# A change to a kernel

A Trainium2 kernel in Tile. Each change is traced through the code before it is run; then its result is given, and at the end why.

## The inputs

From the reference program:

~~~python
D_MODEL = 1024
BATCH = 1
SEQ = 512
DEPTH = 2
GRID_W = 64
CTX_LEN = 256
N_MIXERS = 3
EPS = 1e-6
N_HEADS = 16
N_KV_HEADS = 4
HEAD_DIM = D_MODEL // N_HEADS
Q_PER_KV = N_HEADS // N_KV_HEADS
QKV_DIM = (N_HEADS + 2 * N_KV_HEADS) * HEAD_DIM
ROPE_THETA = 10000.0
Q_BLOCK = 128
POOL_WINDOWS = (2, 4, 8, 16)
POOL_GROUP = D_MODEL // len(POOL_WINDOWS)
SSM_D_INNER = 2 * D_MODEL
SSM_HEAD_DIM = 64
SSM_HEADS = SSM_D_INNER // SSM_HEAD_DIM
SSM_GROUPS = 4
SSM_HPG = SSM_HEADS // SSM_GROUPS
SSM_STATE = 128
SSM_CONV = 4
SSM_CHUNK = 128
SSM_GN = SSM_GROUPS * SSM_STATE
SSM_CONV_DIM = SSM_D_INNER + 2 * SSM_GN
SSM_IN_DIM = SSM_D_INNER + SSM_CONV_DIM + 2 * SSM_HEADS
DT_MIN = 0.001
DT_MAX = 0.1
MOE_GROUPS = 4
MOE_EXPERTS_PER_GROUP = 8
MOE_EXPERTS = MOE_GROUPS * MOE_EXPERTS_PER_GROUP
MOE_TOPK = 2
MOE_HIDDEN = 512
MOE_BLOCK = 256
N_ATTN_LAYERS = (DEPTH + 2) // N_MIXERS
N_POOL_LAYERS = (DEPTH + 1) // N_MIXERS
N_SSM_LAYERS = DEPTH // N_MIXERS
~~~

The reference program's inputs, by name, type and shape:

~~~text
x: float32 [1, 512, 1024]
c: float32 [1, 1024]
ctx: float32 [1, 256, 1024]
c_ctx: float32 [1024]
w_ada: float32 [2, 1024, 6144]
b_ada: float32 [2, 6144]
norm_mix_g: float32 [2, 1024]
norm_ffn_g: float32 [2, 1024]
final_norm_g: float32 [1024]
attn_w_qkv: float32 [1, 1024, 1536]
attn_w_o: float32 [1, 1024, 1024]
attn_q_norm_g: float32 [1, 64]
attn_k_norm_g: float32 [1, 64]
pool_w: float32 [1, 4, 256, 256]
pool_scale: float32 [1, 1024]
ssm_w_in: float32 [0, 1024, 5184]
ssm_conv_w: float32 [0, 4, 3072]
ssm_conv_b: float32 [0, 3072]
ssm_dt_bias: float32 [0, 2, 32]
ssm_a_log: float32 [0, 2, 32]
ssm_d: float32 [0, 2, 32]
ssm_norm_g: float32 [0, 2048]
ssm_w_out: float32 [0, 2048, 1024]
moe_w_router_group: float32 [2, 1024, 4]
moe_w_router_expert: float32 [2, 1024, 32]
moe_w_gate_up: float32 [2, 32, 1024, 1024]
moe_w_down: float32 [2, 32, 512, 1024]
~~~

## The kernel

This version passes the check below. Parts that the changes do not touch are left out, as marked.

~~~python
from collections import deque
from contextlib import ExitStack
import numpy as np
import concourse.bass as bass
import concourse.tile as tile
from concourse import bacc, mybir
from concourse.bass import ds
from concourse.bass_utils import run_bass_kernel_spmd
F32 = mybir.dt.float32
F32R = mybir.dt.float32r
BF16 = mybir.dt.bfloat16
I32 = mybir.dt.int32
# ... lines 13 to 16 left out
D = 1024
KD = D // 128
SEQ = 512
NT = SEQ // 128
# ... lines 21 to 23 left out
HD = 64
# ... lines 25 to 39 left out
RING = 12
# ... lines 41 to 54 left out
def make_consts():
    c = np.zeros((128, NCONST), np.float32)
# ... lines 57 to 80 left out
class Stream:
# ... lines 82 to 86 left out
    def add(self, src, shape, key=None):
        self.todo.append((src, shape, key))
    def fill(self, limit=None):
        if limit is not None:
            self.limit = limit
        while self.todo and self.out < self.limit:
            src, shape, key = self.todo.popleft()
            t = self.pool.tile(shape, F32, tag="s8", name="wt")
            for z, part in enumerate(src if isinstance(src, list) else [src]):
                self.nc.sync.dma_start(t[:, z] if isinstance(src, list) else t, part)
            self.ready.append((key, t))
            self.out += 1
    def get(self, *key):
        while True:
# ... lines 101 to 104 left out
            self.fill(max(self.limit, self.out + 1))
    def done(self, n=1):
        self.out -= n
        self.fill()
# ... lines 109 to 112 left out
def by_two(z):
    return z.rearrange("p (q s k) -> p q k s", s=128, k=2)
def in_two(z):
    return z.rearrange("p (q k s) -> p q k s", s=128, k=2)
class Banks:
    def __init__(self, pool, bufs, names=None):
        self.pool, self.bufs, self.names = pool, bufs, names or {}
    def tile(self, shape, dt, tag=None, name=None, bufs=None):
        tag = self.names.get(tag, tag)
        return self.pool.tile(shape, dt, tag=tag, name=name, bufs=self.bufs[tag])
class Fixed:
    def __init__(self, banks):
        self.tiles = {t: [banks.tile([128, 512], F32, tag=t, name="f" + t) for _ in range(n)] for t, n in banks.bufs.items()}
        self.n = dict.fromkeys(self.tiles, 0)
    def tile(self, shape, dt, tag=None, name=None, bufs=None):
        self.n[tag] += 1
        return self.tiles[tag][self.n[tag] % len(self.tiles[tag])]
class Kernel:
    def __init__(self, tc, a, out, stop=None):
        self.tc, self.nc, self.a, self.out, self.stop = tc, tc.nc, a, out, stop
    def build(self):
        tc, nc, a = self.tc, self.nc, self.a
        with ExitStack() as es:
# ... lines 136 to 144 left out
            self.plan_stream()
            with ExitStack() as sa:
                self.attention_layer(sa)
            with ExitStack() as sm:
                self.mp = pool(sm, "moe", 1)
                self.pm = Banks(pool(sm, "psmoe", 1, space=PSUM),
                                {"g": 1, "u": 1, "t": 1, "y": 2, "ga": 1, "c": 2}, {"tr": "y", "lg": "ga"})
                self.bank = lambda tag: self.pm.tile([128, 512], F32, tag=tag, name="pb")
# ... lines 153 to 166 stand in the diff
    def load_x(self):
        self.xt = [self.big([128, 2, D], F32, "x") for _ in range(2)]
        for j in range(NT):
            self.nc.sync.dma_start(self.x(j), self.a["x"][j * 128:(j + 1) * 128])
    def x(self, j):
        return self.xt[j // 2][:, j % 2]
    def load_consts(self):
        nc, a, cp = self.nc, self.a, self.cp
# ... lines 175 to 180 left out
        self.xc = self.big([128, NC_, D], F32, "xc")
# ... lines 182 to 188 left out
        self.tri_b = cp.tile([128, 128], BF16, name="tri_b")
        self.ones_b = cp.tile([128, 128], BF16, name="ones_b")
        nc.vector.memset(self.ones_b, 1.0)
# ... lines 192 to 198 left out
    def gate_biases(self, i, queue):
        for h, m in enumerate((2, 5)):
            queue.dma_start(self.gates[64 * h:64 * h + 64].rearrange("(j c) n -> j c n", c=32)[:, 0],
                              self.a["b_ada"][i, m * D:(m + 1) * D].rearrange("(j n) -> j n", j=2))
# ... lines 203 to 205 left out
    def plan_stream(self):
        a = self.a
        st = self.st = Stream(self.nc, self.s8)
        def ada(i, b, ks=range(KD)):
            for k in ks:
                st.add(a["w_ada"][i][k * 128:(k + 1) * 128, b * 2048:(b + 1) * 2048], [128, 2048], ("ada", i, b, k))
        def qkv(n):
            for h in range(2):
                st.add(a["attn_w_qkv"][h * 512:(h + 1) * 512, n * 512:(n + 1) * 512].rearrange("(k p) n -> p k n", p=128),
# ... lines 215 to 222 left out
        def out(n, h):
            st.add(a["attn_w_o"][:, 4 * h:4 * h + 4, n * 512:(n + 1) * 512], [128, 4, 512], ("out", n, h))
# ... lines 225 to 232 left out
        def up(i, p):
            if p in ENDS:
                for k in range(KD):
                    st.add([rows2(a["moe_w_gate_up"][i, e], k // 2)[:, k % 2] for e in (2 * p, 2 * p + 1)], [128, 2, D])
                return
            for q in range(4):
                for e in (2 * p, 2 * p + 1):
                    st.add(rows2(a["moe_w_gate_up"][i, e], q), [128, 2, D])
        def down(i, p):
            if p == NPAIR - 1:
                for h in range(2):
                    for q in range(2):
                        st.add([rows2(a["moe_w_down"][i, e], q)[:, :, h * 512:(h + 1) * 512] for e in (2 * p, 2 * p + 1)],
                               [128, 2, 2, 512])
                return
            for q in range(2):
                for e in (2 * p, 2 * p + 1):
                    st.add(rows2(a["moe_w_down"][i, e], q), [128, 2, D])
# ... lines 251 to 270 left out
    def ada_part(self):
        nc = self.nc
        k, j = divmod(self.ada_k, 4)
        if j == 0:
            self.ada_w = self.st.get("ada", *self.ada_ib, k)
        nc.tensor.matmul(self.ada_ps[32 * j:32 * j + 32], self.cond[:, k], self.ada_w[:, j * 512:(j + 1) * 512],
                         start=(k == 0), stop=(k == KD - 1), tile_position=(0, 32 * j))
        if j == 3:
            self.st.done()
# ... lines 280 to 283 left out
    def ada_sums(self, i, b, other=()):
        nc = self.nc
        acc = self.big([128, 2048], F32, "acc")
        self.acc.append(acc)
        for k in range(KD):
            w = self.st.get("ada", i, b, k)
            for j in range(4):
                q = slice(j * 512, (j + 1) * 512)
                if k in other:
                    nc.scalar.activation(w[:, q] if k else acc[:, q], w[:, q], AF.Copy, scale=self.cond[:, k, 0:1])
# ... lines 294 to 299 left out
                if j == 3:
                    self.st.done()
                yield
    def ada_sums2(self, i, b):
        nc = self.nc
        acc = self.big([128, 2048], F32, "acc")
        self.acc.append(acc)
        for k in range(KD):
            w = self.st.get("ada", i, b, k)
            u, v = slice(0, ADA_CUT), slice(ADA_CUT, 2048)
            if k:
                nc.vector.scalar_tensor_tensor(acc[:, u], w[:, u], self.cond[:, k, 0:1], acc[:, u], op0=ALU.mult, op1=ALU.add)
                nc.scalar.activation(w[:, v], w[:, v], AF.Copy, scale=self.cond[:, k, 0:1])
                nc.gpsimd.tensor_tensor(acc[:, v], acc[:, v], w[:, v], op=ALU.add)
            else:
                nc.vector.tensor_scalar(acc[:, u], w[:, u], self.cond[:, k, 0:1], None, op0=ALU.mult)
                nc.scalar.activation(acc[:, v], w[:, v], AF.Copy, scale=self.cond[:, k, 0:1])
            self.st.done()
# ... lines 318 to 328 left out
    def ada_some(self, n):
        for _ in range(n):
            k = next(self.ada, None)
            if k is None:
# ... lines 333 to 343 left out
    def ada_place(self, i, b, rows, tag="tr", no_dve=False):
        nc = self.nc
        eng = nc.gpsimd if no_dve else nc.vector
        if b:
            q = slice(64 * (b - 1), 64 * b)
# ... lines 349 to 389 left out
    def rstd_of(self, ss, n, d, name, fill=None):
# ... lines 391 to 414 left out
    def big(self, shape, dt, name):
        return self.s8.tile(shape, dt, tag="s8", name=name)
    def split(self, w, hi, lo, eng=None):
        self.nc.scalar.activation(hi, w, AF.Copy)
        (eng or self.nc.vector).tensor_tensor(lo, w, hi.bitcast(F32), op=ALU.subtract)
# ... lines 420 to 451 left out
    def project(self, s1):
        nc, a, st, pool, sm, ps, ps3 = self.nc, self.a, self.st, self.pool, self.sm, self.ps, self.ps3
# ... lines 454 to 468 left out
        st.limit = 3
# ... lines 470 to 484 left out
        def scale(js, n, eng, r):
# ... lines 486 to 490 left out
        js = (4, 5)
# ... lines 492 to 509 left out
        def h_make(cond, k):
            tg = f"q{k % 3 + 1}"
            h32 = tp.tile([128, 512], F32, tag=tg, bufs=2, name="h32")
            if cond == 0:
# ... lines 514 to 516 left out
                hi, lo = (hT[z, k // 4][:, k % 4] for z in range(2))
            else:
                hi, lo = (hT[z, 2][:, k:k + 2].rearrange("p k t -> p (k t)") for z in range(2))
# ... lines 520 to 530 left out
        js = range(NT)
# ... lines 532 to 535 left out
        for part in range(2):
# ... lines 537 to 580 left out
        def parted(ch, j, q3, q2, eng=nc.vector):
            if q2 is not None:
                q = q3 if eng is nc.vector else rest[:, 128:128 + 8 * HD].rearrange("p (h d) -> p h d", d=HD)
                eng.tensor_tensor(q, q3, q2, op=ALU.add)
                q3 = q
            hl = ap.tile([128, 8, 2, HD], F32R, name="hl")
            if eng is nc.gpsimd:
                eng.tensor_copy(hl[:, :, 0], q3)
                eng.tensor_tensor(hl[:, :, 1], q3, hl[:, :, 0].bitcast(F32), op=ALU.subtract)
            elif ch < 2:
                self.split(q3, hl[:, :, 0], hl[:, :, 1])
            else:
                self.split(q3[:, :, None, :].to_broadcast([128, NKV, 2, HD]), hl[:, :NKV], hl[:, NKV:])
            return ch, j, hl
# ... lines 595 to 610 left out
        later = []
# ... lines 612 to 628 left out
        def others(n, work):
            def meanwhile():
                if n - 2 in P2:
                    P3[n - 2] = parted(*P2.pop(n - 2))
# ... lines 633 to 661 left out
        N = len(seq)
# ... lines 663 to 665 left out
        hl = parted(*P2.pop(N - 1), nc.gpsimd)
        self.last = lambda: (place(*hl), placed())
        nc.scalar.activation(sm.tile([128, 1], F32, name="warm", bufs=1), self.ones[:, 0:1], AF.Exp)
        self.ada_some(ADA_FIRST)
    def attend(self):
        nc, st, sm, ps, ps3 = self.nc, self.st, self.sm, self.ps, self.ps3
# ... lines 672 to 674 left out
        def scores(n):
            kp, qt, gp, kvl = steps[n]
            P[n] = self.pp.tile([128, 2, NKEY], F32, name="P")
            for g in range(2):
                s = S[n, g] = ps3.tile([128, 1024], F32, tag="S", name="S")
                for n0, n1 in ((0, 512), (512, NKEY)):
                    for part in range(2):
                        nc.tensor.matmul(s[:, n0:n1], self.qT[kp][kvl][:, 2 * gp + g, qt * 128:(qt + 1) * 128],
                                         self.kT[2 * kp + part][:, kvl, n0:n1], start=(part == 0), stop=(part == 1))
# ... lines 684 to 692 left out
        def turn(n, c2):
            if c2 == 0:
                pT[n] = self.big([128, NK, 256], F32, "pT")
# ... lines 696 to 701 left out
        def values(n, cs):
# ... lines 703 to 710 left out
            if gp == 1 and cs[-1] == NK - 1:
                over.append(n // 4)
        def divided(q):
            kp, qt = divmod(q, NT)
            hl = self.ohl[kp, qt // 2][:, :, :, qt % 2 * 128:(qt % 2 + 1) * 128]
            t = R.pop(q)
            nc.vector.tensor_tensor(t[:, 0], o.pop(q), t[:, 1], op=ALU.mult)
            self.split(t[:, 0].rearrange("p (g t) -> p g t", g=4), hl[:, 0], hl[:, 1], nc.gpsimd)
        def inverse(q):
            s = total.pop(q)
            nc.vector.reciprocal(s, s)
            t = self.ap.tile([128, 2, 512], F32, tag="hl", name="on") if q < 7 else self.pp.tile([128, 2, NKEY], F32, name="P")[:, :, :512]
            nc.gpsimd.tensor_copy(t[:, 0].rearrange("p (g e d) -> p g e d", g=4, e=2), s[:, :, :, None].to_broadcast([128, 4, 2, HD]))
# ... lines 724 to 731 left out
        def half_square(j):
            o = self.ap.tile([128, 2, 512], F32, tag="hl", name="ot")
            nc.scalar.activation(o[:, 0], self.x(j)[:, :512], AF.Square, accum_out=self.ssh[0][:, j:j + 1])
        N = len(steps)
        sums = self.ada_sums2(0, 2), self.ada_sums2(1, 0), self.ada_sums(1, 1, (1,))
        out = {}
        for n in range(N + 3):
            if n < N:
                if n % 8 == 0:
                    self.ohl[n // 16, n // 8 % 2] = self.big([128, 2, 4, SEQ // 2], F32R, "ohl")
# ... lines 742 to 744 left out
            if 0 < n <= N:
                d = [turn(n - 1, c2) for c2 in range(2)]
                nc.scalar.activation(*d[0], AF.Copy)
# ... lines 748 to 769 left out
            if N - 9 < n < N:
                st.limit = 2
# ... lines 772 to 798 left out
        st.fill(8)
# ... lines 800 to 802 left out
    def norm_attended(self):
        nc, st, sm, mp, pm, w2 = self.nc, self.st, self.sm, self.mp, self.pm, self.w2
        self.norm_begin()
        self.route_begin()
        r, t = [], {}
        n = 0
        def turn(j, h):
# ... lines 810 to 813 left out
            t[j, h] = mp.tile([128, 512], F32, tag="scat" if n % 3 else "aT", name="xT", bufs=2 if n % 3 else 1)
            n += 1
            nc.scalar.copy(t[j, h], p)
        def add(j, p):
            sl = slice(512, 1024)
            u = mp.tile([128, 512], F32, name="act")
            nc.vector.tensor_mul(u, p, self.gw[:, 0, sl])
            nc.vector.tensor_tensor(self.x(j)[:, sl], self.x(j)[:, sl], u, op=ALU.add)
            u = mp.tile([128, 512], F32, name="act")
            nc.scalar.activation(u, self.x(j)[:, sl], AF.Square, accum_out=self.ssh[1][:, j:j + 1])
        def norm(j, fill=None):
            ss = sm.tile([128, 1], F32, name="ss1")
# ... lines 826 to 844 stand in the diff
            p = pm.tile([128, 512], F32, tag="gu"[j % 2], name="po")
            cut = 4 if j == 1 else 3
            product(j, range(cut), p)
            if j:
                turn(j - 1, 1)
                for h in range(2):
                    self.logits(j - 1, h, t.pop((j - 1, h)))
            turn(j, 0)
            if j:
                hl[j - 1] = self.norm_high(j - 1, r[j - 1])
                self.add_shift(j - 1, r[j - 1])
            if j > 1:
                self.choose(slice(0, 2) if j == 2 else slice(2, 3))
            product(j, range(cut, KD), p)
            add(j, p)
            if j == 1:
                st.fill(10)
            if j < NT - 1:
                norm(j, (lambda: low(j - 1, 0)) if j else None)
                if j:
                    low(j - 1, 1)
            for _ in range(ADA_LAST[3 + j]):
                next(self.sums)
        st.fill(12)
        self.fw = self.gw
        self.row_spread(1, self.fw[:, 0])
        self.rank(range(3))
        self.logits(3, 0, t.pop((3, 0)))
        zeros(4, "c")
        zeros(6, "c")
        turn(3, 1)
        for z in range(2):
            self.one_hot_tile(OH, 0, z)
        norm(3, lambda: low(2, 0))
        gather(4, range(2))
        self.logits(3, 1, t.pop((3, 1)))
        hl[3] = self.norm_high(3, r[3])
        low(2, 1)
        self.one_hot_tile(OH, 0, 2)
        self.add_shift(3, r[3])
        self.choose(slice(3, 4))
        zeros(0, "g")
        zeros(2, "u")
        for k in (6, 0, 2):
            gather(k, range(2))
        for k in (4, 6, 0, 2):
            gather(k, range(2, 3))
        low(3, 0)
        self.rank(range(3, 4))
        self.one_hot_tile(OH, 0, 3)
        self.fullest_of()
        place = self.ada_total(1, 1, True)
        low(3, 1)
        self.spread_two()
        xe = self.big([128, KD, 256], F32, "xe")
        for k in range(0, KD, 2):
            gather(k, range(3, 4), (0,))
# ... lines 902 to 908 stand in the diff
            place()
            yield
        return xe, later()
    def bank(self, tag):
        return self.ps3.tile([128, 512], F32, tag=tag, name="pb")
    def prepare_out(self):
        self.gw = self.big([128, 2, D], F32, "gw")
        self.row_spread(0, self.gw[:, 0])
        self.nc.sync.dma_start(self.gw[:, 1, :NWR], self.a["w_router"][0])
    def row_spread(self, n, to):
        self.nc.sync.dma_start(to, bass.AP(tensor=self.row.tensor, offset=self.row.offset + n * D, ap=[[0, 128], [1, D]]))
# ... lines 920 to 925 left out
    def out_add(self, n, j, p):
        nc = self.nc
        sl = slice(n * 512, (n + 1) * 512)
        t = self.ap.tile([128, 2, 512], F32, tag="hl", name="ot")[:, 0]
        nc.vector.tensor_mul(t, p, self.gw[:, 0, sl])
        nc.vector.tensor_tensor(self.x(j)[:, sl], self.x(j)[:, sl], t, op=ALU.add)
    def router(self, i, dst):
# ... lines 933 to 936 left out
        for k in range(KD):
            nc.tensor.matmul(p[:, :128], B[:, k:k + 1].to_broadcast([128, 128]), self.wr(k), start=(k == 0), stop=(k == KD - 1))
# ... lines 939 to 949 left out
        nc.vector.tensor_tensor(w, w, A[:, :, None].to_broadcast([128, KD, NG + NE]), op=ALU.mult)
    def norm_begin(self):
        self.parts = [[], []]
        self.L = self.sm.tile([128, NT, NG + NE], F32, name="L", bufs=1)
        self.lg = self.bank("lg")
    def norm_high(self, j, r):
        if j % 2 == 0:
            for z in range(2):
                self.parts[z].append(self.big([128, 2, D], F32R, "xnp"))
        hi, lo = (self.parts[z][j // 2][:, j % 2] for z in range(2))
        self.nc.scalar.activation(in_two(hi), by_two(self.x(j)), AF.Copy, scale=r)
        return hi, lo
# ... lines 962 to 976 stand in the diff
            nc.tensor.matmul(self.lg[:, j * 128:(j + 1) * 128], t[:, k * 128:(k + 1) * 128], self.wr(4 * h + k), start=(h + k == 0),
                             stop=(h == 1 and k == 3))
    def add_shift(self, j, r):
        self.nc.vector.scalar_tensor_tensor(self.L[:, j], self.lg[:, j * 128:j * 128 + NG + NE], r, self.bw, op0=ALU.mult,
                                            op1=ALU.add)
    def route_begin(self):
        mp = self.mp
        t = lambda shape, name, dt=F32: mp.tile([128] + shape, dt, name="r_" + name)
        self.m4 = t([NT], "m4")
        self.og, self.both, self.le = t([NT, NG], "og"), t([NT, EPG, NG], "both"), t([NT, EPG], "le")
        self.best = t([NT], "best")
        self.top = [t([NT], f"v{c}") for c in range(2)]
        self.oh8 = [t([NT, EPG], f"oh8{c}") for c in range(2)]
        self.two, self.M = t([NT, EPG], "two"), t([NT, NE], "M", BF16)
        self.oh = [t([NT, NE], f"oh{c}") for c in range(2)]
        self.rk = t([NT, NE], "rk")
        self.fullest = t([1], "fullest", I32)
        self.pr = self.pm.tile([128, 512], F32, tag="t", name="pr")
    def choose(self, js):
        v = self.nc.vector
        n = js.stop - js.start
        b = lambda z, m: z.unsqueeze(len(z.shape)).to_broadcast(list(z.shape) + [m])
        L, og, both, le = self.L[:, js], self.og[:, js], self.both[:, js], self.le[:, js]
        def first(oh, src, best, order, m):
            if n != 2:
                for j in range(n):
                    v.scalar_tensor_tensor(oh[:, j], src[:, j], best[:, j:j + 1], order, op0=ALU.is_ge, op1=ALU.mult)
            else:
                v.tensor_tensor(oh, src, b(best, m), op=ALU.is_ge)
                v.tensor_tensor(oh, oh, order[:, None, :].to_broadcast([128, n, m]), op=ALU.mult)
            s = self.best[:, js]
            v.tensor_reduce(s, oh, axis=AX, op=ALU.max)
            v.tensor_tensor(oh, oh, b(s, m), op=ALU.is_equal)
        G = L[:, :, 0:NG]
        v.tensor_reduce(self.m4[:, js], G, axis=AX, op=ALU.max)
        first(og, G, self.m4[:, js], self.w4, NG)
        v.tensor_tensor(both.rearrange("p j e g -> p j g e"), L[:, :, NG:].rearrange("p j (g e) -> p j g e", g=NG), b(og, EPG),
                        op=ALU.mult)
        v.tensor_reduce(le, both, axis=AX, op=ALU.add)
        for c in range(2):
            top, oh8 = self.top[c][:, js], self.oh8[c][:, js]
            v.tensor_reduce(top, le, axis=AX, op=ALU.max)
            first(oh8, le, top, self.w8, EPG)
            if c == 0:
                v.scalar_tensor_tensor(le, oh8, -BIG, le, op0=ALU.mult, op1=ALU.add)
        two = self.two[:, js]
        v.tensor_add(two, self.oh8[0][:, js], self.oh8[1][:, js])
        self.spread(self.M, two, js)
    def spread(self, to, of, js):
        n = js.stop - js.start
        self.nc.vector.tensor_tensor(to[:, js].rearrange("p j (g e) -> p j g e", g=NG),
                                     of[:, :, None, :].to_broadcast([128, n, NG, EPG]),
                                     self.og[:, js].unsqueeze(3).to_broadcast([128, n, NG, EPG]), op=ALU.mult)
    def rank(self, js):
        nc, pr = self.nc, self.pr
        for j in js:
            for z in range(j + 1):
                nc.tensor.matmul(pr[:, j * NE:(j + 1) * NE], self.tri_b if z == j else self.ones_b, self.M[:, z],
                                 start=(z == 0), stop=(z == j))
        q = slice(js.start, js.stop)
        flat = lambda z: z.rearrange("p a b -> p (a b)")
        nc.vector.scalar_tensor_tensor(flat(self.rk[:, q]), pr[:, js.start * NE:js.stop * NE], 1.0, flat(self.M[:, q]), op0=ALU.add,
                                       op1=ALU.mult)
    def fullest_of(self):
        nc, pr = self.nc, self.pr
        for z in range(NT):
            nc.tensor.matmul(pr[:, NT * NE:(NT + 1) * NE], self.ones_b, self.M[:, z], start=(z == 0), stop=(z == NT - 1))
        nc.vector.tensor_reduce(self.fullest, pr[:, NT * NE:(NT + 1) * NE], axis=AX, op=ALU.max)
# ... lines 1045 to 1056 stand in the diff
        G, top = self.L[:, :, 0:NG], self.top
        pg = t([NT, NG], "pg")
        v.tensor_tensor(pg, G, self.m4[:, :, None].to_broadcast([128, NT, NG]), op=ALU.subtract)
        nc.scalar.activation(pg, pg, AF.Exp)
        gate = t([NT], "gate")
        v.tensor_reduce(gate, pg, axis=AX, op=ALU.add)
        v.reciprocal(gate, gate)
        e2 = t([NT], "e2")
# ... lines 1065 to 1074 left out
        v.tensor_tensor(whl[:, 1], w, whl[:, 0].bitcast(F32), op=ALU.subtract)
        return whl
    def slots(self):
        nc, mp, pm, v = self.nc, self.mp, self.pm, self.nc.vector
        t = lambda shape, name, dt=F32: mp.tile([128] + shape, dt, name="r_" + name)
        b = lambda z, n: z.unsqueeze(len(z.shape)).to_broadcast(list(z.shape) + [n])
        oh, rk, whl = self.oh, self.rk, self.shares()
        yield
        pw = pm.tile([128, 512], F32, tag="c", name="pw")
        tmp = t([NT, NE], "tmp")
        for c in range(2):
# ... lines 1086 to 1088 left out
            ro = mp.tile([128, NT, 128], F32R, tag="scat", name="ro", bufs=2)
            rhs = t([NT, 3, NE], "rhs", F32R)
            v.tensor_tensor(ro.rearrange("p j (e s) -> p j e s", e=2), self.iota[:, None, None, :CAP].to_broadcast([128, NT, 2, CAP]),
                            rc[:, :, None, None].to_broadcast([128, NT, 2, CAP]), op=ALU.is_equal)
# ... lines 1093 to 1101 left out
        for e in range(2):
            q = slice(64 * e, 64 * e + 64)
            v.tensor_copy(self.sinv[q], sl[q, 0, e::2])
            v.tensor_tensor(self.sw[q], sl[q, 1, e::2], sl[q, 2, e::2], op=ALU.add)
    def gather(self, i, k, OH, n, xe):
        nc, pm = self.nc, self.pm
        p = pm.tile([128, 512], F32, tag="t" if k % 2 else "ga", name="pga")
        z = 0
        for j in range(NT):
            for part in range(2):
                nc.tensor.matmul(p[:, :n], self.parts[part][j // 2][:, j % 2, k * 128:(k + 1) * 128], OH[:, j], start=(z == 0),
# ... lines 1113 to 1118 stand in the diff
        if k % 2:
            nc.vector.tensor_scalar(xe, p, A[:, k:k + 1], B[:, k:k + 1], op0=ALU.mult, op1=ALU.add)
        else:
            nc.scalar.activation(xe, p, AF.Identity, bias=B[:, k:k + 1], scale=A[:, k:k + 1])
    def up(self, xe, off, weights, after=lambda k: None):
        nc, mp, pm = self.nc, self.mp, self.pm
        pg = pm.tile([128, 512], F32, tag="g", name="pgate")
        pu = pm.tile([128, 512], F32, tag="u", name="pup")
        for k in range(KD):
            w = weights(k)
            for h, p in enumerate((pg, pu)):
                for e in range(2):
                    nc.tensor.matmul(p[64 * e:64 * e + 64], xe(k)[:, off + 64 * e:off + 64 * e + 64],
                                     w[e][:, h * 512:(h + 1) * 512], start=(k == 0), stop=(k == KD - 1), tile_position=(0, 64 * e))
            after(k)
        act = mp.tile([128, 512], F32, name="act")
        nc.scalar.activation(in_two(act), by_two(pg), AF.Silu)
        nc.vector.tensor_tensor(in_two(act), in_two(act), by_two(pu), op=ALU.mult)
        return act
    def turn_act(self, act):
        nc, mp, pm = self.nc, self.mp, self.pm
        pt = pm.tile([128, 512], F32, tag="g", name="paT")
        for j in range(4):
            nc.tensor.transpose(pt[:, j * 128:(j + 1) * 128], act[:, j * 128:(j + 1) * 128], self.ident)
        aT = mp.tile([128, 4, 128], F32, name="aT")
        nc.scalar.activation(aT.rearrange("p a b -> p (a b)"), pt, AF.Copy)
        return aT
    def down(self, aT, weights, w, gf, after=lambda k: None):
        nc, mp, pm = self.nc, self.mp, self.pm
        py = [pm.tile([128, 512], F32, tag="y", name="py") for _ in range(2)]
# ... lines 1149 to 1155 left out
        y = self.big([128, 2, D], F32R, "y")
# ... lines 1157 to 1159 left out
        for h in range(2):
            nc.vector.tensor_tensor(y[h][:, 1], py[h], y[h][:, 0].bitcast(F32), op=ALU.subtract)
        return y
    def gated(self, py, w, gf, h, y):
        nc = self.nc
        nc.vector.scalar_tensor_tensor(py, py, w, gf[:, h * 512:(h + 1) * 512], op0=ALU.mult, op1=ALU.mult)
        nc.scalar.activation(y[:, 0], py, AF.Copy)
    def scatter(self, inv):
        P = self.mp.tile([128, SEQ], F32R, name="scat", bufs=2)
        self.nc.vector.tensor_scalar(P, self.iota, inv, None, op0=ALU.is_equal)
        return P
    def combine(self, P, y, h, tags=("c",)):
        nc, pm = self.nc, self.pm
        def unit(j):
            p = pm.tile([128, 512], F32, tag=tags[j % len(tags)], name="pc")
            for part in range(2):
                nc.tensor.matmul(p, P[:, j * 128:(j + 1) * 128], y[:, part], start=(part == 0), stop=(part == 1))
# ... lines 1177 to 1179 left out
    def last_down(self, aT, w, gf, inv, after):
        nc, mp, pm, st = self.nc, self.mp, self.pm, self.st
        ss = [self.sm.tile([128, NT], F32, name=f"sq{h}") for h in range(2)]
        P = self.scatter(inv)
        py = [pm.tile([128, 512], F32, tag="y", name="py") for _ in range(2)]
        y = [self.big([128, 2, 512], F32R, "y") for _ in range(2)]
        def products(h, q):
            wd = st.get()
# ... lines 1188 to 1191 left out
            st.done()
        def parted(h):
            self.gated(py[h], w, gf, h, y[h])
            nc.vector.tensor_tensor(y[h][:, 1], py[h], y[h][:, 0].bitcast(F32), op=ALU.subtract)
        def added(h, then=None):
            ps = [pm.tile([128, 512], F32, tag=t, name="pc") for t in ("c", "g", "c", "u")]
            for part in range(2):
                for j in range(NT):
                    nc.tensor.matmul(ps[j], P[:, j * 128:(j + 1) * 128], y[h][:, part], start=(part == 0), stop=(part == 1))
            for j in range(NT):
                xs = self.x(j)[:, h * 512:(h + 1) * 512]
                nc.vector.tensor_add(xs, xs, ps[j])
                nc.scalar.activation(mp.tile([128, 512], F32, name="act"), xs, AF.Square, accum_out=ss[h][:, j:j + 1])
                if then:
                    then(j)
        products(0, 0)
        products(0, 1)
        parted(0)
# ... lines 1210 to 1213 left out
        parted(1)
        nc.vector.tensor_scalar(ss[0], ss[0], 1.0 / D, EPS, op0=ALU.mult, op1=ALU.add)
        r = [self.sm.tile([128, 2], F32, name=f"nr{z}") for z in range(2)]
        steps = [self.rstd_steps(r[z], ss[1][:, 2 * z:2 * z + 2], ss[0][:, 2 * z:2 * z + 2], f"n{z}") for z in range(2)]
        def then(j):
            if j == 2:
                next(steps[0])
        added(1, then)
        def norms():
# ... lines 1223 to 1229 left out
        return norms()
    def overflow(self, i, gf):
        nc, tc, mp, a = self.nc, self.tc, self.mp, self.a
        rko = mp.tile([128, NT, NE], F32, name="r_tmp")
        banks, self.pm = self.pm, Fixed(self.pm)
        pm = self.pm
        wts = self.big([128, 2, D], F32, "wo")
        nc.vector.tensor_copy(rko, self.rk)
        n = nc.values_load(self.fullest[0:1, 0:1], min_val=0, max_val=SEQ, skip_runtime_bounds_check_because="a count of tokens")
        with tc.For_i(CAP, n, CAP):
            nc.vector.tensor_scalar(rko, rko, -float(CAP), None, op0=ALU.add)
            whl = self.shares()
            with tc.For_i(0, NPAIR, 1) as p:
                rp = mp.tile([128, NT, 2], F32, name="rp")
                nc.vector.tensor_copy(rp, rko[:, :, ds(2 * p, 2)])
                wp = mp.tile([128, NT, 8], F32R, name="wp")
                tw = mp.tile([128, 2, NT, 2], F32, name="tw")
                for z in range(2):
                    for c in range(2):
                        nc.vector.tensor_tensor(tw[:, c], self.oh[c][:, :, ds(2 * p, 2)],
                                                whl[:, z, c].bitcast(F32)[:, :, None].to_broadcast([128, NT, 2]), op=ALU.mult)
                    nc.vector.tensor_tensor(wp[:, :, 2 * z:2 * z + 2], tw[:, 0], tw[:, 1], op=ALU.add)
                nc.vector.tensor_copy(wp[:, :, 4:8], self.tcol[:, :, None].to_broadcast([128, NT, 4]))
                OH = mp.tile([128, NT, 128], F32R, tag="scat", name="OHo", bufs=2)
                for j in range(NT):
                    nc.vector.tensor_tensor(OH[:, j].rearrange("p (e s) -> p e s", e=2),
                                            self.iota[:, None, 0:CAP].to_broadcast([128, 2, CAP]),
                                            rp[:, j, :, None].to_broadcast([128, 2, CAP]), op=ALU.is_equal)
                pw = pm.tile([128, 512], F32, tag="t", name="pwo")
                for j in range(NT):
                    nc.tensor.matmul(pw[:, 0:8], OH[:, j], wp[:, j], start=(j == 0), stop=(j == NT - 1))
                s = mp.tile([128, 8], F32, name="so")
                nc.vector.tensor_copy(s, pw[:, 0:8])
                w = mp.tile([128, 1], F32, name="wo")
                for e in range(2):
                    q = slice(64 * e, 64 * e + 64)
                    nc.vector.tensor_tensor(w[q], s[q, e:e + 1], s[q, 2 + e:3 + e], op=ALU.add)
                xe = self.fw[:, 1].rearrange("p (k n) -> p k n", k=KD)
                for k in range(KD):
                    self.gather(i, k, OH, 128, xe[:, k])
                def load(name, k):
                    q = slice(k // 2 * 256, (k // 2 + 1) * 256)
                    nc.sync.dma_start(wts, a[name][i, ds(2 * p, 2), q].rearrange("e (p k) n -> p e k n", k=2)[:, :, k % 2])
                    return wts[:, 0], wts[:, 1]
                act = self.up(lambda k: xe[:, k], 0, lambda k: load("moe_w_gate_up", k))
# ... lines 1275 to 1277 left out
                    for unit in self.combine(P, y[h], h):
                        unit()
        self.pm = banks
    def one_hot_tile(self, OH, g, j):
        self.nc.vector.tensor_tensor(OH[:, j].rearrange("p (e s) -> p e s", e=4),
                                     self.iota[:, None, 0:CAP].to_broadcast([128, 4, CAP]),
                                     self.rk[:, j, 4 * g:4 * g + 4, None].to_broadcast([128, 4, CAP]), op=ALU.is_equal)
    def one_hot(self, g):
        OH = self.mp.tile([128, NT, 256], F32R, name="OH")
# ... lines 1287 to 1296 stand in the diff
            self.gather(i, k, OH[g], 256, xe[g][:, k])
        self.overflow(i, gf)
        early = self.slots()
        st.fill(RING + 2)
        hold, comb = {}, []
        def up_weights(p, k):
            if p in ENDS:
                t = st.get()
                return t[:, 0], t[:, 1]
            if k % 2 == 0:
                hold[0] = [st.get(), st.get()]
            return hold[0][0][:, k % 2], hold[0][1][:, k % 2]
        def down_weights(k):
            if k % 2 == 0:
                hold[0] = [st.get(), st.get()]
            return hold[0][0][:, k % 2], hold[0][1][:, k % 2]
        def used(p, k):
            if p == 0:
                next(early, None)
                if k in (4, 6):
                    next(later, None)
            if p in ENDS:
# ... lines 1319 to 1326 stand in the diff
            if p % 2 == 0 and p + 2 < NPAIR:
                OH[g + 1] = self.one_hot(g + 1)
            act = self.up(lambda k: xe[g][:, k], p % 2 * 128, lambda k: up_weights(p, k), after=lambda k: used(p, k))
            for _ in early:
                pass
            turns = [lambda k=k: gather(g + 1, k) for k in range(p % 2 * 4, p % 2 * 4 + 4)] if g + 1 < NPAIR // 2 else []
            for n in range(3):
                for unit in comb[2 * n:2 * n + 2]:
# ... lines 1335 to 1343 left out
            if p in (NPAIR - 3, NPAIR - 2):
                next(late, None)
            w, inv = self.sw[:, p:p + 1], self.sinv[:, p:p + 1]
            if p == NPAIR - 1:
                nc.scalar.activation(self.sm.tile([128, 1], F32, name="warm", bufs=1), self.rk[:, 0, 0:1], AF.Sqrt)
                return self.last_down(aT, w, gf, inv, then)
            y = self.down(aT, down_weights, w, gf, lambda k: k % 2 and st.done(2))
            P = self.scatter(inv)
            comb = [unit for h in range(2) for unit in self.combine(P, y[h], h)]
    def prepare_pool(self):
        nc, a = self.nc, self.a
        gw = self.gw = self.big([128, 2, D], F32, "gw")
        pw = self.pw = self.big([128, 8, 256], F32, "pw")
        nc.sync.dma_start(gw[:, 1, :NWR], a["w_router"][1])
        self.row_load("pool_scale", lambda h: gw[32 * h:32 * h + 1, 0, :512])
        nc.sync.dma_start(pw, a["pool_w"].rearrange("g (k p) n -> p (g k) n", p=128))
        yield
        for h in range(2):
            row = self.gates[32 * h:32 * h + 1]
            nc.gpsimd.tensor_tensor(row, row, gw[32 * h:32 * h + 1, 0, :512], op=ALU.mult)
        self.row_bcast(self.bank, 2, gw[:, 0])
        for g in range(4):
            nc.gpsimd.tensor_tensor(pw[:, 2 * g:2 * g + 2], pw[:, 2 * g:2 * g + 2],
                                    gw[:, 0, None, g * 256:(g + 1) * 256].to_broadcast([128, 2, 256]), op=ALU.mult)
    def scaled(self, norms, outs):
        nc = self.nc
        engs = nc.vector, None, nc.vector, nc.gpsimd
        for j, r in norms:
            if engs[j] is None:
                nc.scalar.activation(outs[j], self.x(j), AF.Copy, scale=r)
            else:
                engs[j].tensor_scalar(outs[j], self.x(j), r, 0.0, op0=ALU.mult, op1=ALU.add)
    def pool_layer(self, norms):
        nc, mp, pm, st, sm, pw = self.nc, self.mp, self.pm, self.st, self.sm, self.pw
        xn = [self.big([128, 2, D], F32, "xn") for _ in range(2)]
        xnj = [xn[j // 2][:, j % 2] for j in range(NT)]
        self.ada_begin(pm, 1, 2, "ga")
# ... lines 1381 to 1384 left out
        self.scaled(norms, xnj)
        PAD = 16
        A, B = self.AB[1, 1, 0], self.AB[1, 0, 0]
        def turned(k):
            ab = self.big([128, 3, SEQ + 2 * PAD], F32, "pab")
# ... lines 1390 to 1392 left out
            p = pm.tile([128, 512], F32, tag=("y", "c")[k // 2 % 2], name="pt")
            for j in range(NT):
                nc.tensor.transpose(p[:, j * 128:(j + 1) * 128], xnj[j][:, k * 128:(k + 1) * 128], self.ident)
            nc.scalar.activation(h[:, PAD:PAD + SEQ], p, AF.Identity, bias=B[:, k:k + 1], scale=A[:, k:k + 1])
            return ab
        cur, diff = {}, {}
        def sums(k, ab, eng):
# ... lines 1400 to 1402 left out
            w, lo, hi = 2, 1, SEQ + 2 * PAD
            while w < WINDOWS[g]:
                o = w // 2
                eng.tensor_tensor(other[:, lo + o:hi - o], c[:, lo:hi - 2 * o], c[:, lo + 2 * o:hi], op=ALU.add)
                c, other, w, lo, hi = other, c, 2 * w, lo + o, hi - o
# ... lines 1408 to 1410 left out
        def less(k, ab):
            q = slice(PAD, PAD + SEQ)
            c, diff[k] = cur.pop(k)
            nc.vector.scalar_tensor_tensor(diff[k][:, q], c[:, q], 1.0 / WINDOWS[k // 2], ab[:, 0, q], op0=ALU.mult,
                                           op1=ALU.subtract)
        def project(g):
            ps = []
            for jj in range(2):
                p = pm.tile([128, 2, 256], F32, tag=(("g", "u"), ("y", "t"))[g % 2][jj], name="pp")
# ... lines 1420 to 1423 left out
                ps.append(p)
            return g, ps
        ss = sm.tile([128, NT, 4], F32, name="ss16")
        def added(g, ps):
            q = slice(g * 256, (g + 1) * 256)
            for jj in range(2):
                xs = self.xt[jj][:, :, q]
                nc.vector.tensor_add(xs, xs, ps[jj])
                for j in (2 * jj, 2 * jj + 1):
                    junk = mp.tile([128, 256], F32, name="act")
                    nc.scalar.activation(junk, self.x(j)[:, q], AF.Square, accum_out=ss[:, j, g:g + 1])
        xT = []
        def turn(k, tag, eng):
            if not xT:
                xT.extend(self.big([128, 4, 512], F32, "xT") for _ in range(2))
            p = pm.tile([128, 512], F32, tag=tag, name="pb")
            for j in range(NT):
                nc.tensor.transpose(p[:, j * 128:(j + 1) * 128], self.x(j)[:, k * 128:(k + 1) * 128], self.ident)
            (nc.scalar.copy if eng is nc.scalar else nc.vector.tensor_copy)(xT[k // 4][:, k % 4], p)
# ... lines 1443 to 1483 left out
        self.router(1, self.gw[:, 1])
        self.norm_begin()
        nc.tensor.matmul(self.lg, self.tri_b[:, 0:1].to_broadcast([128, 128]), self.ones_b[:, 0:1].to_broadcast([128, 512]), start=True, stop=False)
        turn(6, "y", nc.vector)
        turn(7, "c", nc.scalar)
        turn(4, "y", nc.vector)
        turn(5, "c", nc.scalar)
        logits(0, 1, 6, 7)
# ... lines 1492 to 1513 stand in the diff
    def prepare_final(self):
        self.gn = self.big([128, D], F32, "gn")
        self.row_load("final_norm_g", lambda h: self.gates[32 * h:32 * h + 1])
        yield
        self.row_bcast(self.bank, 2, self.gn)
    def gained(self):
        self.xg = [self.big([128, 512], F32, "xg") for _ in range(NT)]
        for j in range(NT):
            self.nc.gpsimd.tensor_tensor(self.xg[j], self.x(j)[:, :512], self.gn[:, :512], op=ALU.mult)
    def final(self, norms):
        nc = self.nc
        for j, r in norms:
            o = [self.big([128, 512], F32, "o") for _ in range(2)]
            nc.scalar.activation(o[0], self.xg[j], AF.Copy, scale=r)
            nc.vector.scalar_tensor_tensor(o[1], self.x(j)[:, 512:], r, self.gn[:, 512:], op0=ALU.mult, op1=ALU.mult)
            for h in range(2):
                nc.sync.dma_start(self.out[j * 128:(j + 1) * 128, h * 512:(h + 1) * 512], o[h])
def lay_out(inputs):
# ... lines 1532 to 1537 left out
    wo = f("attn_w_o")[0].reshape(2, 2, QPK, HD, D).transpose(1, 3, 0, 2, 4)
    a["attn_w_o"] = np.ascontiguousarray(wo.reshape(128, KD, D))
    wr = np.zeros((2, 128, NWR), np.float32)
# ... lines 1541 to 1547 left out
def program(a, stop=None):
    nc = bacc.Bacc("TRN2", target_bir_lowering=False, num_devices=1)
    aps = {n: nc.dram_tensor(f"in_{n}_dram", v.shape, mybir.dt.from_np(v.dtype), kind="ExternalInput").ap() for n, v in a.items()}
    out = nc.dram_tensor("out_0_dram", (SEQ, D), F32, kind="ExternalOutput").ap()
# ... lines 1552 to 1554 left out
def kernel(**inputs):
# ... lines 1556 to 1558 left out
    return r.results[0]["out_0_dram"].reshape(1, SEQ, D)
~~~

## The check

Each version is built for the chip and then run in the instruction-level simulator with its race detector on. The run must end, and the outputs must be finite and agree with the reference within bounds. A version can fail by a data race, a semaphore race, a deadlock, NaN or inf, wrong values, a read of memory that it has not written, or a refusal by the build. The simulator fills memory that was never written with NaN and refuses most reads of bytes that still belong to an earlier tile. Tile gives a tile its slot at its first write; tiles of one tag take their slots in the order in which the code first writes them, while other ready work may be reordered; a deadlock over slots is found when the kernel is built.

## Change 1, to the kernel above

~~~diff
--- before.py
+++ after.py
@@ -153,14 +153,13 @@
                 xe, later = self.norm_attended()
                 if self.stop == "attn":
                     return self.dump_x()
-                norms = self.moe(0, self.prepare_pool(), first=xe, later=later)
+                norms = self.moe(0, self.prepare_pool(), xe, later=later)
                 if self.stop == "moe0":
                     return self.dump_x()
-                self.pool_layer(norms)
+                xe = self.pool_layer(norms)
                 if self.stop == "pool":
                     return self.dump_x()
-                self.route()
-                self.final(self.moe(1, self.prepare_final(), self.gained))
+                self.final(self.moe(1, self.prepare_final(), xe, self.gained))
     def dump_x(self):
         for j in range(NT):
             self.nc.sync.dma_start(self.out[j * 128:(j + 1) * 128], self.x(j))
@@ -826,19 +825,10 @@
             nc.vector.tensor_add(ss, self.ssh[0][:, j:j + 1], self.ssh[1][:, j:j + 1])
             r.append(self.rstd_of(ss, 1, D, f"n1{j}", fill))
         OH = mp.tile([128, NT, 256], F32R, name="OH")
-        banks, hl = {}, {}
+        self.banks, hl = {}, {}
         low = lambda j, k: self.norm_low(j, r[j], *hl[j], k)
-        def zeros(k, tag):
-            banks[k] = pm.tile([128, 512], F32, tag=tag, name="pga")
-            nc.tensor.matmul(banks[k], self.tri_b[:, 0:1].to_broadcast([128, 128]), self.ones_b[:, 0:1].to_broadcast([128, 512]),
-                             start=True, stop=False)
-        def gather(k, js, parts=range(2)):
-            for z in range(2):
-                for j in js:
-                    for part in parts:
-                        nc.tensor.matmul(banks[k][:, z * 256:(z + 1) * 256],
-                                         self.parts[part][j // 2][:, j % 2, (k + z) * 128:(k + z + 1) * 128], OH[:, j], start=False,
-                                         stop=(z == 1 and j == NT - 1 and part == 1))
+        zeros = self.zeros
+        gather = lambda k, js, parts=range(2): self.gather_part(OH, k, js, parts)
         def product(j, ks, p):
             self.matmul3(p, lambda z, k: self.ohl[k // 4, j // 2][:, z, k % 4, j % 2 * 128:(j % 2 + 1) * 128], w2, ks)
         for j in range(NT):
@@ -902,7 +892,7 @@
         for k in range(0, KD, 2):
             gather(k, range(3, 4), (1,))
             for z in range(2):
-                self.modulated(0, k + z, banks[k][:, z * 256:(z + 1) * 256], xe[:, k + z])
+                self.modulated(0, k + z, self.banks[k][:, z * 256:(z + 1) * 256], xe[:, k + z])
         def later():
             self.gate_biases(1, nc.scalar)
             yield
@@ -962,15 +952,6 @@
     def norm_low(self, j, r, hi, lo, k):
         self.nc.vector.scalar_tensor_tensor(in_two(lo)[:, :, k], by_two(self.x(j))[:, :, k], r, in_two(hi.bitcast(F32))[:, :, k],
                                             op0=ALU.mult, op1=ALU.subtract)
-    def split_norm(self, j, r, y=None):
-        nc = self.nc
-        hi, lo = self.norm_high(j, r)
-        if y is None:
-            for k in range(2):
-                self.norm_low(j, r, hi, lo, k)
-        else:
-            nc.scalar.activation(in_two(y), by_two(self.x(j)), AF.Copy, scale=r)
-            nc.gpsimd.tensor_tensor(lo, y, hi.bitcast(F32), op=ALU.subtract)
     def logits(self, j, h, t):
         nc = self.nc
         for k in range(4):
@@ -1045,12 +1026,6 @@
     def spread_two(self):
         for c in range(2):
             self.spread(self.oh[c], self.oh8[c], slice(0, NT))
-    def route(self):
-        self.route_begin()
-        self.choose(slice(0, NT))
-        self.rank(range(NT))
-        self.fullest_of()
-        self.spread_two()
     def shares(self):
         nc, mp, v = self.nc, self.mp, self.nc.vector
         t = lambda shape, name, dt=F32: mp.tile([128] + shape, dt, name="r_" + name)
@@ -1113,6 +1088,17 @@
                                  stop=(z == 2 * NT - 1))
                 z += 1
         self.modulated(i, k, p[:, :n], xe)
+    def zeros(self, k, tag):
+        p = self.banks[k] = self.pm.tile([128, 512], F32, tag=tag, name="pga")
+        self.nc.tensor.matmul(p, self.tri_b[:, 0:1].to_broadcast([128, 128]), self.ones_b[:, 0:1].to_broadcast([128, 512]), start=True,
+                              stop=False)
+    def gather_part(self, OH, k, js, parts=range(2)):
+        for z in range(2):
+            for j in js:
+                for part in parts:
+                    self.nc.tensor.matmul(self.banks[k][:, z * 256:(z + 1) * 256],
+                                          self.parts[part][j // 2][:, j % 2, (k + z) * 128:(k + z + 1) * 128], OH[:, j], start=False,
+                                          stop=(z == 1 and j == NT - 1 and part == 1))
     def modulated(self, i, k, p, xe):
         nc = self.nc
         A, B = self.AB2[i][:, :KD], self.AB2[i][:, KD:]
@@ -1287,10 +1273,10 @@
         for j in range(NT):
             self.one_hot_tile(OH, g, j)
         return OH
-    def moe(self, i, late, then=lambda: None, first=None, later=iter(())):
+    def moe(self, i, late, first, then=lambda: None, later=iter(())):
         nc, st = self.nc, self.st
         gf = self.fw[:, 0]
-        xe, OH = ({0: first}, {}) if first is not None else ({}, {0: self.one_hot(0)})
+        xe, OH = {0: first}, {}
         def gather(g, k):
             if k == 0:
                 xe[g] = self.big([128, KD, 256], F32, "xe")
@@ -1319,8 +1305,6 @@
                 st.done()
             elif k % 2:
                 st.done(2)
-        for k in range(KD if first is None else 0):
-            gather(0, k)
         st.limit -= 2
         for p in range(NPAIR):
             g = p // 2
@@ -1492,22 +1476,51 @@
         st4 = sm.tile([128, NT], F32, name="ss4")
         nc.vector.tensor_reduce(st4, ss, axis=AX, op=ALU.add)
         r = self.rstd_of(st4, NT, D, "n4")
-        y = []
-        def parted(j):
-            if j % 2 == 0:
-                y.append(self.big([128, 2, D], F32, "y"))
-            self.split_norm(j, r[:, j:j + 1], y[j // 2][:, j % 2])
-        parted(0)
+        hl = {}
+        def high(j):
+            hl[j] = self.norm_high(j, r[:, j:j + 1])
+        def low(j, k):
+            self.norm_low(j, r[:, j:j + 1], *hl[j], k)
+        high(0)
         turn(2, "y", nc.vector)
         turn(3, "c", nc.scalar)
+        low(0, 0)
         logits(4, 5, 2, 3)
+        high(1)
+        low(0, 1)
+        low(1, 0)
+        self.route_begin()
         for j in range(NT):
             self.add_shift(j, r[:, j:j + 1])
         st.fill(RING + 1)
-        for j in range(1, NT):
-            parted(j)
+        self.choose(slice(0, NT))
         self.fw = self.gw
         self.row_bcast(self.bank, 5, self.fw[:, 0], nc.scalar)
+        for j in (2, 3):
+            high(j)
+        self.banks = {}
+        for k, tag in ((0, "g"), (2, "u"), (4, "c"), (6, "c")):
+            self.zeros(k, tag)
+        low(1, 1)
+        self.rank(range(NT))
+        OH = mp.tile([128, NT, 256], F32R, name="OH")
+        for j in range(2):
+            self.one_hot_tile(OH, 0, j)
+        self.fullest_of()
+        for j in range(2, NT):
+            self.one_hot_tile(OH, 0, j)
+            for k in range(2):
+                low(j, k)
+        self.spread_two()
+        xe = self.big([128, KD, 256], F32, "xe")
+        for js in (range(2), range(2, 3)):
+            for k in range(0, KD, 2):
+                self.gather_part(OH, k, js)
+        for k in range(0, KD, 2):
+            self.gather_part(OH, k, range(3, 4))
+            for z in range(2):
+                self.modulated(1, k + z, self.banks[k][:, z * 256:(z + 1) * 256], xe[:, k + z])
+        return xe
     def row_load(self, name, rows):
         for h in range(2):
             self.nc.sync.dma_start(rows(h), self.a[name].rearrange("(h n) -> h n", h=2)[h:h + 1])
~~~

### Trace

1. The diff, hunk by hunk.
   - Call site: `pool_layer` returns `xe`; `route()` goes; `moe(1, ...)` receives `xe`.
   - `norm_attended`: local `zeros`/`gather` become methods, and `banks` becomes `self.banks`.
   - `split_norm` and `route` are removed.
   - `zeros` and `gather_part` are added on PSUM tags g, u, c, c.
   - `moe`: `first` is required, and the loop `gather(0, k)` goes.
   - End of `pool_layer`: `y` tiles (tag s8) go. High/low splitting, routing, `OH`, the gather of group 0 and `xe` (tag s8) come in.

2. Arguments. `moe(0, self.prepare_pool(), xe, later=later)` binds `first=xe`. `moe(1, self.prepare_final(), xe, self.gained)` binds `first` and `then`. `next(later, None)` on `iter(())` returns None. In `norm_attended` the lambda passes `OH`, k, js and parts through, and `self.banks = {}` precedes every `zeros`. Names resolve.

3. Is every byte of `self.parts` written before a gather reads it? `high(0)` makes both tiles of pair 0. `low(0,0)`, `low(0,1)`, `low(1,0)` and `low(1,1)` all come after `high(0)`/`high(1)`. Then `high(2)`, `high(3)`, and in the loop over j = 2, 3 both k. `in_two(lo)[:, :, k]` is [128, 4, 128], so two values of k cover 1024 columns. The value is x·r − hi in the permuted layout, which equals the removed `y - hi`. All 4 rows of both parts are filled before `gather_part`.

4. Routing order. `add_shift` for j = 0..3 fills `self.L` after all logits; `choose(slice(0, NT))` has n = 4 and takes the loop branch. `rank(range(NT))` writes pr columns 0:128 and `rk`. `one_hot_tile` for j = 0..3 follows `rank`, and `fullest_of` uses pr columns 128:160. `spread_two` precedes `moe`, where `slots` and overflow use `oh`. Moving `route_begin` earlier only asks for tag t after `project(3)` and `added` have used it. That order closes.

5. PSUM accumulation. `zeros` writes all 512 columns on 128 partitions with `start=True`. The Trainium skill on PSUM says such a matmul clears the bank's bits and sets those it writes, so a later matmul with `start=False` adds. The zero row comes from column 0 of `tri_b`, built in left-out lines and used the same way in the first layer. For k = 0 the halves z = 0, 1 take j = 0, 1, then 2, then 3, both parts: 8 products each, complete. `stop` is true at z = 1, j = 3, part 1. Four banks g, u, c, c are live, besides t (pr) and ga (lg). The two c tiles follow `turn(3, "c")` and `turn(5, "c")`, each evacuated by a copy. Eight banks suffice.

6. Operands. `modulated` runs on Vector or Scalar with PSUM in and SBUF out. `norm_low` has SBUF operands that both start at partition 0. `row_bcast` comes before `zeros`. `AB2[1]` was needed at the corresponding place in the old `moe(1)`. These are legal.

7. `OH` in moe: one tile of tag OH. `OH[1] = self.one_hot(1)` at p = 0 follows the gathers of group 0, which precede `moe` entirely, so the slot frees.

8. Tag s8 up to the return. `st.fill(RING + 1)` holds 13 weight tiles that nothing consumes until `up` at p = 0. After it come `xnp` hi and lo of pair 1, then `xe`. Live at the return: x 2, gw 1, xnp 4, ring 13, xe 1 = 21. The xT tiles are released by logits, which do not need later slots.

9. What does `moe(1)` ask for before the ring moves? `self.overflow(i, gf)` stands before `st.fill(RING + 2)` and before any `st.get`. It allocates `wts = self.big([128, 2, D], F32, "wo")` outside its loops, and their body uses it. Inside, `combine(P, y[h], h)` takes a `y`, and `down` allocates `y = self.big(...)`. Peak: 21 + wo + y = 23 slots. Formerly the loop `gather(0, k)` stood after overflow, so `xe` was not yet written: 20 + 2 = 22.

10. Is 23 available? The bufs of s8 are in left-out lines 136 to 144. The other printed peaks can be counted.
   - Layer 0 fills only 12 before overflow, with `xe` already live: 2 + 1 + 4 + 12 + 1 + 2 = 22.
   - After overflow `st.fill(RING + 2)`: 2 + 1 + 4 + 14 + 1 = 22.
   - Steady state with ring 12: 2 + 1 + 4 + 12 + two xe + one y = 22.
   - Old layer 1: 22.

   Four places reach exactly 22, and the extra tile in the old `RING + 1` matches `xe` not being there. Only the new layer 1 needs 23. Whether left-out lines hold another tile in layer 0 (an `acc` until `place()`, for instance), which would imply a larger pool, is not shown.

11. Consequence if the pool has 22. In overflow `y` is the 23rd tile. Of the holders, the 13 ring tiles wait for `up` and `down` after overflow, `parts` for later gathers, `xe` for `up`, gw for gating, and x for the end. None can be released before `y` is written, so instructions wait in a cycle. The loop is traced at build even when no expert overflows at run time, so the cycle is found then.

12. Weighing. Values, PSUM and coverage close in steps 3 to 6. The one place left is the s8 count: `xe` moved ahead of overflow with the fill left at `RING + 1`. The repeated total of 22 makes a full pool more likely than a spare slot, though the constant is not printed. The forecast is a deadlock over slots at build; if a slot is spare, the version should pass.

Verdict before the run: it deadlocks (chance of passing: 38 in 100).

### Result

The version deadlocked.

~~~text
DeadlockException: Deadlock detected!
Tile wo_7322 (needed by I-7331, BassTileLoopBlock from kernel.py::1225) is waiting for a slot of tag 's8' of pool 's8' (bufs=22); only 21 of that tag's slots are held (by gw_6356, wt_6654, wt_6661, wt_6671, wt_6702, wt_6746, wt_6817, wt_6824, wt_6878, wt_6885, wt_6932, wt_6938, wt_7001, wt_7166, x_2988, x_2989, xe_7240, xnp_7111, xnp_7112, xnp_7200, xnp_7201), but this control-flow block can't start until as many are free as its body uses.
If the tiles on a line above must be live at the same time, raise bufs= for their tag or give some of them another tag.
  line 1570, in kernel: nc = program(a)
  line 1565, in program: with tile.TileContext(nc) as tc:
~~~

## Trying a fix

Steps 9 to 11 found it. The message lists 21 held s8 slots of 22: 13 `wt`, 4 `xnp`, 2 `x`, `gw_6356` and `xe_7240`. The overflow block needs two more, for `wo_7322` and `y`. `st.fill(RING + 1)` must shrink by one.

~~~diff
--- before.py
+++ after.py
@@ -1493,5 +1493,5 @@
         for j in range(NT):
             self.add_shift(j, r[:, j:j + 1])
-        st.fill(RING + 1)
+        st.fill(RING)
         self.choose(slice(0, NT))
         self.fw = self.gw
~~~

With 12 weight tiles the held count is 2 + 1 + 4 + 12 + 1 = 20, and `wo` with `y` makes 22, as in layer 0. After overflow `st.fill(RING + 2)` gives 21 + 1 = 22 again, since the block's two tiles are free by then. The remaining risk is a fault hidden by the deadlock, in the new PSUM banks or in left-out lines; the same sequence already works in layer 0, so passing is likely. Chance of passing: 86 in 100.

The patched version passed the check.

The run confirms that one weight tile fewer before `overflow` lets the build and the check pass; the patched version was not run on a chip. The patch cures the shortage and gives up one early prefetch.

In the forecast, the total of 22 after `overflow` is right; it is made up of the 20 tiles that stay and the two that `st.fill(RING + 2)` adds. "The same sequence" is false: layer 0 calls `zeros(4, "c")` first, layer 1 starts with bank 0 on tag g.

## Why change 1 failed

The message states the rule that decides the case: a control-flow block "can't start until as many are free as its body uses". The slots must therefore hold every tile that is still to be used after the overflow loops and leave one free for each further tile that the loops' body uses, here `wo` and `y`.

Before the change, the loop `gather(0, k)` stood after `overflow` and wrote `xe` first only there. That order left room for the thirteenth weight tile that the fill asked for.

On a chip. The build stops while the instructions are being ordered, so no program exists and nothing reaches a chip.

The trace in hindsight. Steps 8 to 11 decided it, and the message bears out their count of the tiles held at the return.

Step 11 is false in part: "In overflow `y` is the 23rd tile", with the cycle following from `y`. The count is right, but the message has `wo` itself waiting, because the block needs slots for all that its body uses before it starts.

Step 10 inferred the limit from repeated peaks, since the `bufs` lines are left out; that was a guess, and the result settles it at 22. Its doubt about a spare slot falls. The trace named no second fault, and the patched version showed none.

To carry over. When a change makes a tile live before a loop block, add up the slots of its tag that stay held until after the block, prefetched ring tiles included, plus one for each further tile that the block's body uses, and compare the sum with that tag's `bufs`.
